# A change to a kernel

A Trainium2 kernel in raw Bass. Each change is traced through the code before it is run; then its result is given, and at the end why.

## The inputs

From the reference program:

~~~python
D_MODEL = 1024
BATCH = 1
SEQ = 256
DEPTH = 1
D_MIX = D_MODEL
HG_WIDTH = D_MIX // 2
HG_DK = 128
HG_DV = 128
HG_HEADS = HG_WIDTH // HG_DV
HG_CHUNK = 64
NSA_WIDTH = D_MIX - HG_WIDTH
NSA_DH = 64
NSA_HEADS = NSA_WIDTH // NSA_DH
NSA_KV_HEADS = 2
NSA_GROUP = NSA_HEADS // NSA_KV_HEADS
CMP_LEN = 32
CMP_STRIDE = 16
SLC_LEN = 64
SLC_TOPK = 16
WIN = 512
Q_BLOCK = 128
PLE_DIM = 256
PEER_HEADS = 8
PEER_NKEYS = 128
PEER_N = PEER_NKEYS * PEER_NKEYS
PEER_DKEY = 256
PEER_TOPK = 16
PEER_TOKEN_BLOCK = 128
EPS = 1e-6
KV_WIDTH = NSA_KV_HEADS * NSA_DH
SPLIT_SIZES = (HG_WIDTH, HG_WIDTH, HG_WIDTH, HG_WIDTH, NSA_WIDTH,
               KV_WIDTH, KV_WIDTH, KV_WIDTH, KV_WIDTH, KV_WIDTH, KV_WIDTH, 3 * NSA_HEADS)
SPLIT_POINTS = tuple(int(v) for v in np.cumsum(SPLIT_SIZES)[:-1])
D_IN = int(sum(SPLIT_SIZES))
DEPTH_2 = 2
SB_HEADS = 8
SB_HEAD_DIM = 64
SB_WIDTH = SB_HEADS * SB_HEAD_DIM
RET_HEADS = 4
RET_HEAD_DIM = 128
RET_WIDTH = RET_HEADS * RET_HEAD_DIM
def setup_inputs(seed=0):
    out = dict(first_inputs(seed))
    for name, value in second_inputs(seed + 1).items():
        if name != "x":
            out[name + "_2"] = value
    return out
def setup_inputs(seed=0):
    import zlib
    import numpy as np
    out = dict(_drawn_inputs(seed))
    spreads = {}
    factors = {'hg_lb_logits': 4.315,
     'hg_out_norm': 3.004,
     'nsa_q_norm': 2.741,
     'nsa_k_norm': 2.976,
     'ple_gate_norm': 8.0,
     'sb_q_gain_2': 8.0,
     'sb_k_gain_2': 8.0,
     'ret_out_gain_2': 7.243,
     'gla_b_alpha_2': 3.708,
     'gla_out_gain_2': 7.808,
     'ffn_norm_g_2': 3.412,
     'ffn_conv_b_2': 8.0}
    for name, (base, spread) in spreads.items():
        noise = np.random.default_rng([zlib.crc32(name.encode()), seed]).standard_normal(out[name].shape)
        drawn = base * np.exp(spread * noise) if base else spread * noise
        out[name] = __import__('jax').numpy.asarray(drawn.astype(out[name].dtype))
    for name, factor in factors.items():
        out[name] = (out[name] * factor).astype(out[name].dtype)
    return out
~~~

## The kernel

This version passes the check below. Parts that the changes do not touch are left out, as marked.

~~~python
from contextlib import ExitStack
import numpy as np
import concourse.bass as bass
from concourse import mybir
F32 = mybir.dt.float32
U32 = mybir.dt.uint32
F32R = mybir.dt.float32r
I32 = mybir.dt.int32
ALU = mybir.AluOpType
ACT = mybir.ActivationFunctionType
X = mybir.AxisListType.X
P = 128
T, D = 256, 1024
TT, KD = T // P, D // P
# ... lines 15 to 21 left out
NH, NG, DH = 8, 2, 64
CMP_LEN, CMP_STRIDE = 32, 16
NCMP = (T - CMP_LEN) // CMP_STRIDE + 1
PH, NK, TOPK = 8, 128, 16
PAIRS = PH * TOPK
HPAIR = 2
UNITS = PH // HPAIR * TT
UROWS = HPAIR * TOPK
PAIR_UNITS = UNITS // TT
SK_ORDER = [0, 1, PAIR_UNITS, PAIR_UNITS + 1] + [c + PAIR_UNITS * tt for c in range(2, PAIR_UNITS) for tt in range(TT)]
GATHER_SLOTS = 8
VALUE_SLOTS = GATHER_SLOTS + 4
DIAGS = 8
EARLY_CASTS = {12: 0, 21: 1, 26: 2}
LATE_CAST = 2
EMBEDDING_TURN, EMBEDDING_AT = (1, 4), ((1, 14), (1, 18))
EMBEDDING_TURN_READ, EMBEDDING_READ = (1, 10), (1, 25)
GATE_STEPS = {2: (0, 0, 0), 5: (0, 0, 2), 8: (0, 0, 1), 11: (0, 1, 0), 14: (0, 1, 2), 17: (0, 1, 1),
              20: (1, 0, 0), 23: (1, 0, 2), 26: (1, 0, 1)}
SCORE_BANKS = 2
LAST_ON_PE = (0, 3, 6)
TOKEN_BANK = (6, 2)
def v_on_pe(u, b):
    return u < UNITS - 1 or b % GATHER_SLOTS in LAST_ON_PE
def value_slot(u, b):
    return b % GATHER_SLOTS if u == UNITS - 1 else (u * UROWS + b) % VALUE_SLOTS
def rows_in_slot(u, b):
    rows_ = [(u_, b_) for u_ in range(u + 1) for b_ in range(UROWS if u_ < u else b)]
    return [row for row in rows_ if value_slot(*row) == value_slot(u, b)]
def pe_rows_before(u, b):
    return u * UROWS + sum(v_on_pe(u, b_) for b_ in range(b))
def vec_rows_before(u, b):
    return u * UROWS + b - pe_rows_before(u, b)
DFF = 2816
FT = DFF // P
FCH = FT // 2
FHALF = 2048
FUNITS = 3 * FCH
HQ, HF, HI, HGT, NQ, NKC, NVC, NKS, NVS, NKW, NVW, NGATE, D_IN1 = (
    0, 512, 1024, 1536, 2048, 2560, 2688, 2816, 2944, 3072, 3200, 3328, 3352)
RING = 3
G_MIX, G_LB, FIRST_ROWS = 0, 8, 16
G_OUT1, G_PLE, G_MIX2, G_FFN2, G_OUT2, G_OUT3 = 16, 24, (32, 40), (48, 56), 64, 72
G_SBQ, G_SBK, G_NQ, G_KC, G_KS, G_KW, G_BAL, G_COLS = 80, 81, 82, 83, 84, 85, 86, 90
G_ROWS, G_ONE = G_COLS - FIRST_ROWS, G_OUT2
CW_ROWS = 4 * FT
C_COLS = {}
_at = 0
for _name, _n in (("ident", P), ("dist", TT * T), ("cbias", TT * NH * NCMP), ("cmask", TT * NCMP),
                  ("cos", TT * 64), ("sin", TT * 64), ("decay", HH * T), ("negstrict", P), ("negones", P),
                  ("sbmask", P), ("causal", CH), ("sel", NH * NCMP), ("blk", NH), ("iota", TOPK)):
# ... lines 73 to 77 left out
def shape_constants():
    c = np.zeros((P, C_WIDTH), np.float32)
    def put(name, a):
        lo, hi = C_COLS[name]
        c[:a.shape[0], lo:hi] = a.reshape(a.shape[0], -1)
# ... lines 83 to 155 left out
PLAN = bank_plan()
def split_plan():
    units, home = [], {}
    places = {"ple_gate_w": (("scores", 0), ("scores", 1), ("state", 0), ("arena", 4)),
# ... lines 160 to 163 left out
              "odd_w_in": (("key", 0), ("up_x", 0), ("up_x", 1)) + (("wX", 0), ("wX", 1), ("mixed", 0)) * 3 + (("wX", 0),),
              "odd_w_out": (("wX", 1), ("wX", 0), ("arena", 0), ("arena", 2))}
    for name, chunks in (("ple_gate_w", 2), ("even_w_in", 7), ("even_w_out", 2), ("odd_w_in", 7), ("odd_w_out", 2)):
        at = 0
# ... lines 168 to 173 left out
MIX_UNITS, MIX_HOME = split_plan()
# ... lines 175 to 199 left out
def two_blocks(nc, a, consts, out):
    with ExitStack() as ctx:
        def sb(name, shape, dt=F32):
            return ctx.enter_context(nc.sbuf_tensor(name, shape, dt))
        def sem(name):
            return ctx.enter_context(nc.semaphore(name))
        h = sb("h", [P, TT, D])
        with ExitStack() as rounded:
            m_lo, m_hi = (rounded.enter_context(nc.sbuf_tensor(n_, [P, KD, T], F32R)) for n_ in ("m_lo", "m_hi"))
        hn = sb("hn", [P, TT, D])
        xT = sb("xT", [P, KD, T])
        with ExitStack() as rounded:
            hi_mixed, hi_proj, hi_arena, hi_state, hi_wX = (rounded.enter_context(nc.sbuf_tensor(*t)) for t in (
                ("hi_mixed", [P, FHALF], F32R),
                ("hi_proj", [P, 7168], F32R),
                ("hi_arena", [P, 8, 1024], F32R),
                ("hi_state", [P, TT * HH * DK + 3 * HH * GLA_DV], F32R),
                ("hi_wX", [P, 2, FHALF], F32R)))
        with ExitStack() as outside_ffn:
            mixed, proj, arena, k2tok, state, wX = (outside_ffn.enter_context(nc.sbuf_tensor(*t, F32)) for t in (
                ("mixed", [P, TT, D]),
                ("proj", [P, 7168]),
                ("arena", [P, 8, 1024]),
                ("k2tok", [P, TT, HH * DK]),
                ("state", [P, 3, HH * GLA_DV]),
                ("wX", [P, 4096])))
        w_hi = [sb(f"w_hi{j}", [P, FHALF], F32R) for j in range(2)]
        w_lo = [sb(f"w_lo{j}", [P, FHALF], F32R) for j in range(2)]
        x_hi, x_lo = (sb(n_, [P, KD, T], F32R) for n_ in ("x_hi", "x_lo"))
        g_hi, g_lo = (sb(n_, [P, FT, T], F32R) for n_ in ("g_hi", "g_lo"))
        conv = sb("conv", [P, 2, 2, T])
        spare = sb("end_of_mixers", [P, 1024])
        with ExitStack() as rounded:
            lo_ring = rounded.enter_context(nc.sbuf_tensor("lo_ring", [P, RING, 4096], F32R))
        ring = sb("ring", [P, RING, 4096])
        hi_key = sb("hi_key", [P, KD * 16], F32R)
        reset = sb("reset", [P, 1024])
        aTm = sb("aTm", [P, HH * TT, P])
        cst = sb("cst", [P, C_WIDTH])
        gcol = sb("gcol", [P, 96])
        cw = sb("cw", [P, 2, CW_ROWS])
        pe_col = sb("pe_col", [P, 2, CMP_LEN])
        w2 = sb("w2", [DH, 2, DH])
        walpha = sb("walpha", [16, 512])
        gaT = sb("gaT", [16, T])
        ss = sb("ss", [P, len(NORMS), 2, TT])
        var = sb("var", [P, len(ROOTS), 32])
        std = sb("std", [P, len(ROOTS), 32])
        rstd = std
        lbw = sb("lbw", [P, 6, HH])
        dec = sb("dec", [P, 2, HH * NCH])
        hid = sb("hid", [DH, 4, NCMP])
        kvc = sb("kvc", [NCMP, 4, DH])
        kcd = sb("kcd", [NCMP, NG, 2, DH])
        kcT = sb("kcT", [P, NG, NCMP])
        cst8 = sb("cst8", [P, 3, TT * NH])
        nmx = sb("nmx", [P, TT * NH, 2])
        sums = sb("sums", [P, TT, 2, NH])
        coef = sb("coef", [P, TT, 3, NH])
        gates = sb("gates", [P, TT, 24])
        routes = sb("routes", [P, UNITS * UROWS], U32)
        dots = sb("dots", [P, UNITS * UROWS])
        gatew = sb("gatew", [P, UNITS * UROWS])
        ps = ctx.enter_context(nc.psum_tensor("ps", [P, 8, 512], F32))
        psf = ps[:].rearrange("p b n -> p (b n)")
# ... lines 265 to 271 left out
        def tokens(lo, n, tt=None):
            v = proj[:].rearrange("p (t n) -> p t n", t=TT)
            return v[:, :, lo:lo + n] if tt is None else v[:, tt, lo:lo + n]
        def pair(turn):
            return psf[:, turn * 1024:(turn + 1) * 1024]
# ... lines 277 to 290 left out
        v_slots += [ring[:, RING_PLACE[CHUNK_AT["peer_wq"] + 3][0], 1024 * j:1024 * j + 1024] for j in range(VALUE_SLOTS - GATHER_SLOTS)]
# ... lines 292 to 341 left out
        u_landed = [sem(f"u_landed{i}") for i in range(GATHER_SLOTS)]
        v_landed = [sem(f"v_landed{i}") for i in range(VALUE_SLOTS)]
        u_used, v_pe_used, v_dve_used, diag_ready, token_ready = map(sem, (
            "u_used", "v_pe_used", "v_dve_used", "diag_ready", "token_ready"))
# ... lines 346 to 360 left out
        for layer in range(2):
            weights[f"up{layer}"] = a["ffn_w_up_2"][layer].rearrange("(k p) (u n) -> p k u n", p=P, u=2)
            weights[f"down{layer}"] = a["ffn_w_down_2"][layer].rearrange("(k p) n -> p k n", p=P)
        def value_landed(u, b):
            return v_landed[value_slot(u, b)], 16 * (len(rows_in_slot(u, b)) + 1)
# ... lines 366 to 375 left out
        rows_on_vector = psf[:, 512 * TILE_BANK["ple", 1]:512 * TILE_BANK["ple", 1] + D]
        def token_tile(tt):
            return psf[:, 512 * TOKEN_BANK[tt]:512 * TOKEN_BANK[tt] + D]
        def chunk_width(name, c):
            return min(512, weights[name].shape[2] - 512 * c)
        def slot(i, of=ring):
# ... lines 382 to 385 left out
                return beside_loaded, 16 * N_BESIDE
            at, side, n, _ = RING_PLACE[i]
            return chunk_loaded[at], 16 * n
        def product_slot(i):
            name, c = CHUNKS[i]
            n = chunk_width(name, c)
            return slot(i)[:, 0:KD * n].rearrange("p (k n) -> p k n", k=KD)
        def query_row(c, k):
            if CHUNK_AT["peer_wq"] + c in BESIDE_RING:
                return query_rows[k // 2][:, 512 * (k % 2):512 * (k % 2) + 512]
            return product_slot(CHUNK_AT["peer_wq"] + c)[:, k, :]
        def mix_weights(j):
            i, half = MIX_UNITS[j]
            name, c = CHUNKS[i]
            n = chunk_width(name, c)
            if MIX_HOME[j][0] == "key":
                place_ = (slice(0, KD), slice(0, n))
            elif by_features_chunk(i):
                place_ = (slice(0, KD), slice(half * n // 2, (half + 1) * n // 2))
            else:
                place_ = (slice(half * KD // 2, (half + 1) * KD // 2), slice(0, n))
            w, lo = (slot(i, t)[:, 0:KD * n].rearrange("p (k n) -> p k n", k=KD)[:, place_[0], place_[1]] for t in (ring, lo_ring))
            kind, at = MIX_HOME[j]
            if kind == "proj":
                return w, lo, hi_proj[:].rearrange("p (t n) -> p t n", t=TT)[:, :, 0:1024].rearrange("p t (k n) -> p t k n", k=2)
            hi = {"key": lambda: hi_key[:], "up_x": lambda: (x_hi, x_lo)[at][:].rearrange("p k t -> p (k t)"),
                  "arena": lambda: hi_arena[:, at:at + 2, :].rearrange("p a n -> p (a n)"),
                  "scores": lambda: hi_proj[:, 2048 + FHALF * at:][:, 0:FHALF],
                  "state": lambda: hi_state[:, TT * HH * DK:][:, 0:FHALF],
                  "turned": lambda: hi_state[:, FHALF * at:][:, 0:FHALF],
                  "mixed": lambda: hi_mixed[:], "wX": lambda: hi_wX[:, at, :]}[kind]()
            return w, lo, hi.rearrange("p (k n) -> p k n", n=w.shape[2])
        def row_of(w, k):
            return w[:, k, :] if len(w.shape) == 3 else w[:, k // 2, k % 2, :]
        def by_features_chunk(i):
            return CHUNK_AT["odd_w_in"] <= i < CHUNK_AT["odd_w_in"] + 3
        def mix_free(j):
            i, half = MIX_UNITS[j]
            if half == 0 and MIX_HOME[j][0] != "key":
                return mix_done, sum(1 for i_, half_ in MIX_UNITS[:j + 1] if half_ == 0 and MIX_HOME[MIX_AT[i_, 0]][0] != "key")
            return chunk_done, i + 1
        def unit_weights(j):
            layer, k = j // FUNITS, j % FUNITS
            if k < 2 * FCH:
                i, lo = CHUNK_AT[f"up{layer}"] + k // 2, FHALF * (k % 2)
            else:
                i, lo = CHUNK_AT[f"down{layer}"] + k - 2 * FCH, 0
            return i, slot(i)[:, lo:lo + FHALF]
        def turned_to(name):
            return x_hi if name.startswith("ffn") else m_hi if name in MIX_TURNS else xT
        def read_out(i):
            turn_, used = PLAN[i]
            return pair_read[turn_], used[turn_] + 1
        def unit_free(j):
            before, k = unit_weights(j - 2)[0], (j - 2) % FUNITS
            if k < 2 * FCH and k % 2 == 0:
                return unit_done, (j - 2) // FUNITS * FCH + k // 2 + 1
# ... lines 443 to 448 left out
        def root_over(heads):
            return root_row[:].unsqueeze(1).broadcast_to((P, heads, T))
        blockctx = ctx.enter_context(nc.Block())
        @blockctx.sync
        def _(sp):
            for tt in range(TT):
                sp.dma_start(h[:, tt, :], a["x"][0, tt * P:(tt + 1) * P, :]).then_inc(x_in[tt], 16)
            for i, (name, c) in enumerate(CHUNKS):
                if i in BESIDE_RING:
                    continue
                if i == CONSTANTS_BEHIND:
                    at = C_COLS["ident"][1]
                    sp.dma_start(cst[:, at:C_WIDTH], consts[:, at:C_WIDTH]).then_inc(consts_in, 16)
                if (name, c) == ("peer_wq", 1):
                    early = weights["peer_wq"][:, :, 1024:1536]
                    sp.wait_ge(cl_o_done, 2)
                    sp.dma_start(grid(query_rows[0], 2, 512), early[:, 0:2, :]).then_inc(beside_loaded, 16)
                    sp.dma_start(grid(query_rows[1], 2, 512), early[:, 2:4, :]).then_inc(beside_loaded, 16)
                    sp.wait_ge(s_done, TT * NH)
                    sp.dma_start(ple_weights, a["ple_proj"][0].rearrange("(k p) n -> p k n", p=P)).then_inc(beside_loaded, 16)
                    sp.wait_ge(tile_turned, 2 * TILE_TURNS.index(("out1", 1)) + 2)
                    sp.dma_start(mixed[:].rearrange("p a (k n) -> p (a k) n", k=2), early[:, 4:8, :]).then_inc(beside_loaded, 16)
                at, _, _, free = RING_PLACE[i]
                if free:
                    sp.wait_ge(chunk_done, free)
                if i == CHUNK_AT["even_w_in"]:
                    sp.wait_ge(v_pe_used, pe_rows_before(UNITS - 1, UROWS) - 1)
                if name.startswith("up"):
                    dst = slot(i)[:].rearrange("p (u k n) -> p u k n", u=2, k=KD)
                    sp.dma_start(dst, weights[name][:, :, :, 256 * c:256 * c + 256].rearrange("p k u n -> p u k n")).then_inc(chunk_loaded[at], 16)
                elif name.startswith("down"):
                    if c % 2 == 0:
                        rows_ = min(4, FT - 2 * c)
                        dst = slot(i)[:, 0:D * rows_].rearrange("p (k n) -> p k n", k=rows_)
                        sp.dma_start(dst, weights[name][:, 2 * c:2 * c + rows_, :]).then_inc(chunk_loaded[at], 16)
                else:
                    n = chunk_width(name, c)
                    sp.dma_start(product_slot(i), weights[name][:, :, 512 * c:512 * c + n]).then_inc(chunk_loaded[at], 16)
            for half_ in range(2):
                at = slice(512 * half_, 512 * half_ + 512)
                sp.wait_ge(*half_added("end", half_))
                sp.dma_start(out[0].rearrange("(t p) d -> p t d", p=P)[:, :, at], h[:, :, at]).then_inc(out_stored, 16)
            sp.wait_ge(out_stored, 32)
        @blockctx.tensor
        def _(pe):
            mm = nc.tensor.matmul
            def turn(name):
                n = TURNS.index(name)
                src = mixed if name.startswith("out") else hn
                pe.wait_ge(src_ready, FULL_TURNS.index(name) + TT)
                for b in range(4):
                    for k in (2 * b, 2 * b + 1):
# ... lines 501 to 561 left out
            def begin(i):
                turn_, used = PLAN[i]
# ... lines 564 to 567 left out
            def by_tokens(i, lo, n, col0):
                w = product_slot(i)
                for tt in range(TT):
                    o = psf[:, 1024 * PLAN[i][0] + 512 * tt + col0:][:, 0:n]
# ... lines 572 to 575 left out
            def by_features(i, tiles, m=P):
                w = product_slot(i)
                for j in range(tiles):
                    o = psf[0:m, 1024 * PLAN[i][0] + T * j:][:, 0:T]
# ... lines 580 to 583 left out
            def split_unit(i, half, steps, last_step, tiles=None):
                j = MIX_AT[i, half]
                _, lo, hi = mix_weights(j)
                turn_name = [m for m in MIX_TURNS if MIX_FIRST[m] <= i][-1]
                pe.wait_ge(mix_hi, scalar_casts(j))
                features, key = by_features_chunk(i), MIX_HOME[j][0] == "key"
                tiles = tiles or (range(1) if key else range(TT))
                for tile in tiles:
                    for step in steps:
                        w, x_ = ((hi, m_hi), (lo, m_hi), (hi, m_lo))[step]
# ... lines 594 to 597 left out
                        for k in range(lo.shape[1]):
                            ends = last_step and step == steps[-1]
                            if features:
                                x_ready(k)
                                m = min(P, w.shape[2])
                                o = psf[0:m, 1024 * PLAN[i][0] + T * (2 * half + tile):][:, 0:T]
                                last = mm(o, w[:, k, tile * P:tile * P + m], x_[:, k, :], start=(step == k == 0), stop=(ends and k == KD - 1))
                            else:
                                k_ = half * KD // 2 + k
                                x_ready(k_)
                                o = psf[:, 1024 * PLAN[i][0] + 512 * tile:][:, 0:512]
                                last = mm(o, x_[:, k_, tile * P:(tile + 1) * P], row_of(w, k), start=(step == k_ == 0),
                                          stop=(ends and k_ == KD - 1), skip_group_check=True)
                if last_step and tiles[-1] == (0 if key else TT - 1):
                    last.then_inc(chunk_done if half or key else mix_done, 1)
# ... lines 613 to 664 left out
            def chunk_adds(n, c, dv, value, add_banks):
# ... lines 666 to 673 left out
                for hd in range(HH):
                    o = psf[:, 512 * add_banks[c][hd * dv // 512] + hd * dv % 512:][:, 0:dv]
# ... lines 676 to 678 left out
            def chunk_outputs(n, dv, q2, value, o_banks, tiles=range(TT)):
                for tt in tiles:
                    for hd in range(HH):
                        o = psf[:, 512 * o_banks[tt][hd * dv // 512] + hd * dv % 512:][:, 0:dv]
# ... lines 683 to 739 left out
            def peer_keys():
                pe.wait_ge(keys_in, 16)
                pe.wait_ge(cols_ready, 2)
                for hc in range(2 * PH):
                    last = nc.tensor.transpose(psf[:, 2048 + hc * P:2048 + (hc + 1) * P], keys_raw[:, hc, :], ident)
# ... lines 745 to 934 left out
            def both_queries(c, bank):
                i1 = CHUNK_AT["peer_wq"] + c
                begin(i1)
                for j in range(2 * HPAIR):
                    for k in range(KD):
                        last = mm(psf[:, 512 * bank + T * j:][:, 0:T], query_row(c, k)[:, j * P:(j + 1) * P], xT[:, k, :],
# ... lines 941 to 989 left out
            pe.wait_ge(sk_read, UNITS)
            for u in range(UNITS):
                if u == PAIR_UNITS:
                    pe.wait_ge(u_used, PAIR_UNITS * UROWS)
                for b in range(UROWS):
# ... lines 995 to 998 left out
                    if v_on_pe(u, b):
# ... lines 1000 to 1002 left out
                        for half_ in range(2):
                            last = mm(ps[:, 4 + 2 * (u // PAIR_UNITS) + half_, :], diags[n % DIAGS], v_slots[value_slot(u, b)][:, 512 * half_:512 * half_ + 512],
                                      start=(u % PAIR_UNITS == b == 0),
                                      stop=(u % PAIR_UNITS == PAIR_UNITS - 1 and pe_rows_before(u, b + 1) == pe_rows_before(u, UROWS)),
                                      skip_group_check=True)
                        last.then_inc(v_pe_used, 1)
                    if (u, b) == (UNITS - 2, 8):
                        for half_ in range(2):
                            expert_turn(0, half_)
                    if u == UNITS - 1 and b in GATE_STEPS:
                        c, half_, step = GATE_STEPS[b]
                        if half_ == step == 0:
                            if c:
                                pe.wait_ge(u_used, UNITS * UROWS)
# ... lines 1017 to 1066 left out
            free = 1 - PLAN[i1 + 6][0]
            def rope_turns(kind):
                pe.wait_ge(qk_ready, 3 + kind)
                if kind == 0:
                    pe.wait_ge(pair_read[free], PLAN[i1 + 7][1][free])
                else:
                    pe.wait_ge(qk_read, 9)
                for j in range(HH):
                    for tt in range(TT):
                        last = nc.tensor.transpose(psf[:, 1024 * free + j * T + tt * P:][:, 0:P],
# ... lines 1077 to 1079 left out
            for c in range(3, 7):
                begin(i1 + c)
                for half in range(2):
                    j = MIX_AT[i1 + c, half]
                    _, lo, hi = mix_weights(j)
# ... lines 1085 to 1087 left out
                    for steps in ((0, 2), (1,)):
                        if steps == (1,):
                            pe.wait_ge(mix_lo, j + 1)
                        for tt in range(TT):
                            o = psf[:, 1024 * PLAN[i1 + c][0] + 512 * tt:][:, 0:512]
                            for step in steps:
                                w, x_ = ((hi, m_hi), (lo, m_hi), (hi, m_lo))[step]
                                for k in range(KD // 2):
                                    k_ = half * KD // 2 + k
                                    last = mm(o, x_[:, k_, tt * P:(tt + 1) * P], row_of(w, k), start=(step == k_ == 0),
# ... lines 1098 to 1110 left out
            for i in range(HH + 1):
                if i == HH - 1:
                    out_turn("out2", 0, sb_read, NH)
                if i < HH:
# ... lines 1115 to 1118 left out
                    o = psf[:, 1024 * free + 512 * (i % 2):][:, 0:T + P]
                    mm(o[:, 0:T], rT[:, 4 + i, 0:P], rT[:, i, :], start=True, stop=True)
                    mm(o[:, T:T + P], rT[:, 4 + i, P:T], rT[:, i, P:T], start=True, stop=True).then_inc(ret_s, 1)
                if i >= 1:
                    u = i - 1
                    pe.wait_ge(ret_d, u + 1)
                    d_ = block(u % 2)[:, 0:T + P]
                    v_ = [tokens(2560 + u * DK, DK, tt) for tt in range(TT)]
                    mm(ps[:, 4, u * DK:(u + 1) * DK], d_[:, 0:P], v_[0], start=True, stop=True)
                    mm(ps[:, 5, u * DK:(u + 1) * DK], d_[:, P:T], v_[0], start=True, stop=False)
                    mm(ps[:, 5, u * DK:(u + 1) * DK], d_[:, T:T + P], v_[1], start=False, stop=True).then_inc(ret_o, 1)
            out_product("even_w_out", "ffn2a", "out2", src_ready, FULL_TURNS.index("out2") + TT)
            def conv_ffn(layer):
                name = "ffn2" + "ab"[layer]
                i1 = CHUNK_AT[f"up{layer}"]
                def up_part(c, u, f, steps, ks):
                    j = FUNITS * layer + 2 * c + u
                    hi, lo = (w[j % 2][:].rearrange("p (k n) -> p k n", k=KD) for w in (w_hi, w_lo))
                    o = psf[:, 1024 * PLAN[i1 + c][0] + 512 * u + T * f:][:, 0:T]
                    for step in steps:
                        w, x_ = ((hi, x_hi), (lo, x_hi), (hi, x_lo))[step]
                        for k in ks:
                            last = mm(o, w[:, k, f * P:(f + 1) * P], x_[:, k, :], start=(step == k == 0 and not c == 0 < f),
                                      stop=(step == (1 if c else 2) and k == KD - 1), skip_group_check=(c == 0))
                    return last
                def down_part(c, tt, half_):
                    j = FUNITS * layer + 2 * FCH + c
                    hi, lo = (w[j % 2][:].rearrange("p (k n) -> p k n", k=2) for w in (w_hi, w_lo))
                    for w, g_ in ((hi, g_hi), (hi, g_lo), (lo, g_hi)):
                        if w is lo and tt == half_ == 0:
                            pe.wait_ge(lo_ready, j + 1)
                        for k in range(2):
                            last = mm(ps[:, 4 + 2 * tt + half_, :], g_[:, 2 * c + k, tt * P:(tt + 1) * P], w[:, k, 512 * half_:512 * half_ + 512],
                                      start=(c == k == 0 and w is hi and g_ is g_hi), stop=(c == FCH - 1 and w is lo and k == 1), skip_group_check=True)
                    return last
                low, high = range(KD // 2), range(KD // 2, KD)
                begin(i1)
                half_ready(name, 0)
                for u in range(2):
                    pe.wait_ge(lo_ready, FUNITS * layer + u + 1)
                    for f in range(2):
                        up_part(0, u, f, (0, 1), low)
                        if u == f == 0:
                            pe.wait_ge(low_ready, 2 * LATE_SCALE.index(name) + 1)
                        up_part(0, u, f, (2,), low)
                    if u == 0:
                        half_turn(name, 1)
                half_ready(name, 1)
                for u in range(2):
                    for f in range(2):
                        up_part(0, u, f, (0, 1), high)
                        if u == f == 0:
                            pe.wait_ge(low_ready, 2 * LATE_SCALE.index(name) + 2)
                        last = up_part(0, u, f, (2,), high)
                        if u == f == 0:
                            root_turn(name)
                    last.then_inc(unit_done if u == 0 else chunk_done, 1)
                for c in range(1, FCH):
                    begin(i1 + c)
                    for u in range(2):
                        j = FUNITS * layer + 2 * c + u
                        pe.wait_ge(hi_ready, j + 1)
                        for f in range(2):
                            up_part(c, u, f, (0, 2), range(KD))
                            if f == 0:
                                pe.wait_ge(lo_ready, j + 1)
                            last = up_part(c, u, f, (1,), range(KD))
                        last.then_inc(unit_done if u == 0 else chunk_done, 1)
                i1 = CHUNK_AT[f"down{layer}"]
                def down_begin(c):
                    begin(i1 + c)
                    pe.wait_ge(hidden_ready, layer * FCH + c + 1)
                    pe.wait_ge(hi_ready, FUNITS * layer + 2 * FCH + c + 1)
                for c in range(FCH - 2):
                    down_begin(c)
                    for tt in range(TT):
                        for half_ in range(2):
                            last = down_part(c, tt, half_)
                    last.then_inc(chunk_done, 1)
                c = FCH - 2
                down_begin(c)
                for tt in range(TT):
                    down_part(c, tt, 0)
                down_part(c, 0, 1)
                down_begin(c + 1)
                for tt in range(TT):
                    last = down_part(c + 1, tt, 0)
                last.then_inc(half_done, 1)
                down_part(c, 1, 1).then_inc(chunk_done, 1)
# ... lines 1208 to 1213 left out
            def key_and_queries(steps, ks, halves=(None, 0, 1)):
                for half_ in halves:
                    key = half_ is None
                    i = i1 if key else i1 + 1
                    j = MIX_AT[i, 0 if key else half_]
                    _, lo, hi = mix_weights(j)
                    pe.wait_ge(mix_lo, j + 1)
                    for tile in range(1 if key else 2):
                        m = 16 if key else P
                        o = psf[0:m, 1024 * PLAN[i][0] + (0 if key else T * (2 * half_ + tile)):][:, 0:T]
                        for step in steps:
                            w, x_ = ((hi, m_hi), (lo, m_hi), (hi, m_lo))[step]
                            for k in ks:
                                last = mm(o, w[:, k, tile * P:tile * P + m], x_[:, k, :], start=(step == k == tile == 0),
# ... lines 1228 to 1248 left out
            for n in range(1, 7):
# ... lines 1250 to 1266 left out
                if n == 1:
                    pe.wait_ge(small_in, 32)
                    pe.wait_ge(*read_out(i1))
                    for hd in range(HH):
                        last = mm(psf[:, 4 * 512 + T * hd:][:, 0:T], walpha[:, hd * DK:(hd + 1) * DK], gaT[:], start=True, stop=True)
# ... lines 1272 to 1282 left out
        def _(act):
# ... lines 1284 to 1319 left out
            def gate_sigmoid(c, tt):
                src, k = pair(PLAN[CHUNK_AT["ple_gate_w"] + c][0]), ROOTS.index("ple")
# ... lines 1322 to 1333 left out
            def turn(name):
                n, g = TURNS.index(name), TURN_GAIN[name]
                for b in (1, 3):
                    act.wait_ge(turn_done, 4 * n + b + 1)
                    for k in (2 * b, 2 * b + 1):
                        col = G_ONE if g is None else g + k
# ... lines 1340 to 1342 left out
            def mix_cast(j, *first):
# ... lines 1344 to 1350 left out
                w, _, hi = mix_weights(j)
                if MIX_HOME[j][0] == "proj":
                    w = w.rearrange("p (t k) n -> p t k n", t=TT)
                do(hi, w, ACT.Copy).then_inc(mix_hi, 1)
            def chunk(i):
                act.wait_ge(chunk_done, i + 1)
                return pair(PLAN[i][0]).rearrange("p (t n) -> p t n", t=TT)
            def copy_tokens(i, col, n=512):
                src = chunk(i)
                do(tokens(col, n), src[:, :, 0:n], ACT.Copy).then_inc(pair_read[PLAN[i][0]], 1)
# ... lines 1361 to 1375 left out
            lo, hi = C_COLS["ident"]
            act.dma_start(cst[:, lo:hi], consts[:, lo:hi]).then_inc(ident_in, 16)
# ... lines 1378 to 1411 left out
            do(wX[:, 2048:4096], psf[:, 2048:4096], ACT.Copy).then_inc(loadT_ready, 1)
# ... lines 1413 to 1436 left out
            def tile_turn(name, tt, halves):
                n, bank, g = TILE_TURNS.index((name, tt)), TILE_BANK[name, tt], TURN_GAIN[name]
                for half_ in halves:
                    act.wait_ge(tile_turned, 2 * n + half_ + 1)
                    for k in range(4 * half_, 4 * half_ + 4):
                        col = G_ONE if g is None else g + k
# ... lines 1443 to 1461 left out
            def token_copied(tt):
                act.wait_ge(tile_src, TILE_TURNS.index(("peer", tt)) + 1)
                if tt == 1:
                    act.wait_ge(pair_read[1], PLAN[CHUNK_AT["ple_proj"] + 1][1][1])
# ... lines 1466 to 1518 left out
            def logits_exp(u):
                part = slice(u * UROWS, (u + 1) * UROWS)
                act.wait_ge(idx_ready, u + 1)
                do(gatew[:, part], gatew[:, part], ACT.Exp).then_inc(best_exp, 1)
            def head_gelu(u, hd):
                part = slice(u * UROWS + hd * TOPK, u * UROWS + (hd + 1) * TOPK)
# ... lines 1525 to 1534 left out
            for c, bank in ((2, 2), (3, 0)):
                query(c, psf[:, 512 * bank:512 * bank + 1024])
# ... lines 1537 to 1544 left out
            for u in range(UNITS):
                for b in range(UROWS):
# ... lines 1547 to 1551 left out
                    if u == UNITS - 2 and b in EARLY_CASTS:
                        mix_cast(MIX_AT[CHUNK_AT["ple_gate_w"], 0] + EARLY_CASTS[b], (idx_ready, UNITS))
                    if (u, b) == (UNITS - 1, LATE_CAST):
                        mix_cast(MIX_AT[CHUNK_AT["ple_gate_w"], 0] + 3, (u_used, UNITS * UROWS))
                    if (u, b) == (UNITS - 1, 0):
# ... lines 1557 to 1560 left out
                    if (u, b) == (UNITS - 2, 14):
                        expert_copy(0)
                    if u == UNITS - 1 and b == 24:
                        sqrt_table("ple")
                        expert_square(0)
                    if b == 8 and u + 1 < UNITS:
                        logits_exp(u + 1)
                    if b == 18 and u + 1 < UNITS:
                        head_gelu(u + 1, 0)
                    if v_on_pe(u, b):
# ... lines 1571 to 1574 left out
                        do(diags[n % DIAGS], ident, ACT.Copy, scale=gatew[:, u * UROWS + b:u * UROWS + b + 1]).then_inc(diag_ready, 1)
# ... lines 1576 to 1587 left out
            def copy_scaled(i, col, kind, name):
# ... lines 1589 to 1592 left out
                last.then_inc(pair_read[PLAN[i][0]], 1)
            for c in range(2):
                act.wait_ge(chunk_done, i1 + c + 1)
                gate_sigmoid(c, 1).then_inc(pair_read[PLAN[i1 + c][0]], 1)
# ... lines 1597 to 1622 left out
            free = 1 - PLAN[i1 + 6][0]
# ... lines 1624 to 1669 left out
            def conv_ffn(layer):
                name, j = "ffn2" + "ab"[layer], FUNITS * layer
# ... lines 1672 to 1689 left out
                for k in range(2 * FCH + 2, FUNITS):
                    cast(j + k)
            def cast(j):
# ... lines 1693 to 1697 left out
                do(w_hi[j % 2][:], w, ACT.Copy).then_inc(hi_ready, 1)
# ... lines 1699 to 1739 left out
            for tt in range(TT):
                act.wait_ge(cl_o_done, 2 + tt + 1)
                do(block(6 + tt), psf[:, 2048 + 1024 * tt:2048 + 1024 * (tt + 1)], ACT.Square).then_inc(gla_sq, 1)
# ... lines 1743 to 1751 left out
        def _(dve):
# ... lines 1753 to 1783 left out
            def tile_turn(name, tt):
                n, bank, g = TILE_TURNS.index((name, tt)), TILE_BANK[name, tt], TURN_GAIN[name]
                dve.wait_ge(tile_turned, 2 * n + 1)
                for k in range(4):
                    col = G_ONE if g is None else g + k
# ... lines 1789 to 1806 left out
            def turn(name):
                n, g = TURNS.index(name), TURN_GAIN[name]
                for b in (0, 2):
                    dve.wait_ge(turn_done, 4 * n + b + 1)
                    for k in (2 * b, 2 * b + 1):
                        col = G_ONE if g is None else g + k
# ... lines 1813 to 1822 left out
            def half_low(name, half_):
# ... lines 1824 to 1826 left out
                hi, lo = (x_hi, x_lo) if name.startswith("ffn") else (m_hi, m_lo)
                for k in range(4 * half_, 4 * half_ + 4):
                    ins = v.scalar_tensor_tensor(lo[:, k, :], ps[:, turn_bank(name, k // 2), (k % 2) * T:(k % 2 + 1) * T],
                                                 gcol[:, g + k:g + k + 1], hi[:, k, :].bitcast(F32), ALU.mult, ALU.subtract)
# ... lines 1831 to 1838 left out
            def residual(name, turn_name, first_unit):
                i1 = CHUNK_AT[name]
                for c in range(2):
# ... lines 1842 to 1848 left out
                    v.tensor_tensor(o, o, pair(PLAN[i1 + c][0]).rearrange("p (t n) -> p t n", t=TT), ALU.add)\
                        .then_inc(pair_read[PLAN[i1 + c][0]], 1)
            def split(j):
                w = unit_weights(j)[1]
                dve.wait_ge(hi_ready, j + 1)
                v.tensor_tensor(w_lo[j % 2][:], w, w_hi[j % 2][:].bitcast(F32), ALU.subtract).then_inc(lo_ready, 1)
            def mix_split(j):
                w, lo, hi = mix_weights(j)
                if MIX_HOME[j][0] == "proj":
                    w, lo = (x.rearrange("p (t k) n -> p t k n", t=TT) for x in (w, lo))
                if j in VECTOR_CASTS:
# ... lines 1860 to 1862 left out
                    link(v.tensor_copy(hi, w))
                else:
                    dve.wait_ge(mix_hi, scalar_casts(j))
                v.tensor_tensor(lo, w, hi.bitcast(F32), ALU.subtract).then_inc(mix_lo, 1)
# ... lines 1867 to 1874 left out
            def over(ap, shape):
                return ap.unsqueeze(len(shape) - 1).broadcast_to(shape)
            def chunk_decays():
# ... lines 1878 to 1882 left out
                v.tensor_tensor(grid(block(2), HH, T), grid(pair(PLAN[i1 + 2][0]), HH, T), root_over(HH), ALU.mult)\
                    .then_inc(pair_read[PLAN[i1 + 2][0]], 1)
# ... lines 1885 to 1892 left out
            def tails_of_chunks():
                cum = grid(block(4), HH * NCH, CH)
                end = cum[:, :, CH - 1:CH].broadcast_to((P, HH * NCH, CH))
# ... lines 1896 to 1899 left out
            def chunk_masked(n, a_bank):
                dve.wait_ge(cl_a_done, n + 1)
                for cc in range(2):
                    part = slice(CH * cc, CH * cc + CH)
                    mask = cview("causal").bitcast(I32)[part].unsqueeze(1).broadcast_to((CH, HH * TT, CH))
                    ins = v.copy_predicated(aTm[part, :, part], mask, grid(ps[part, a_bank, :], HH * TT, CH))
                ins.then_inc(cl_a_ready, 1)
            def chunk_state(n, c, dv, add_banks):
                dve.wait_ge(cl_add_done, 3 * n + c + 1)
                for hd in range(HH):
                    new = psf[:, 512 * add_banks[c][hd * dv // 512] + hd * dv % 512:][:, 0:dv]
# ... lines 1911 to 1967 left out
            for g in range(NG):
                hs = slice(g * NH // NG, (g + 1) * NH // NG)
                val = ps[0:NH * NCMP, 3, T + g * DH:T + (g + 1) * DH].unsqueeze(1).broadcast_to((NH * NCMP, NH // NG, DH))
# ... lines 1971 to 2009 left out
            def hg_cumulated():
# ... lines 2011 to 2013 left out
                mid = cum[:, :, CH // 2 - 1:CH // 2].broadcast_to((P, HH * NCH, CH))
# ... lines 2015 to 2042 left out
            def compressed_weights():
                dve.wait_ge(cs_exp, 1)
                for tt in range(TT):
                    m = grid(cview("cmask"), TT, NCMP)[:, tt, :].unsqueeze(1).broadcast_to((P, NH, NCMP))
# ... lines 2047 to 2054 left out
            def shift(u):
# ... lines 2056 to 2059 left out
                d_ = grid(cview("dist"), TT, T)[:, tt, 0:nk].unsqueeze(1).broadcast_to((P, 2, nk))
# ... lines 2061 to 2148 left out
            best_v, best_i = (grid(small[:, 192 + UROWS * j:192 + UROWS * (j + 1)], HPAIR, TOPK) for j in range(2))
            place, pick = (small[:, 256 + 64 * j:320 + 64 * j] for j in range(2))
            halves = [small[:, 384 + UROWS * j:384 + UROWS * (j + 1)] for j in range(3)]
# ... lines 2152 to 2167 left out
            def best_keys(u, hd):
# ... lines 2169 to 2172 left out
                link(v.tensor_tensor(grid(grid(cand, HPAIR, TOPK * TOPK)[:, hd, :], TOPK, TOPK), over(top_v[:, 2 * hd, :], (P, TOPK, TOPK)),
                                     top_v[:, 2 * hd + 1, :].unsqueeze(1).broadcast_to((P, TOPK, TOPK)), ALU.add))
# ... lines 2175 to 2178 left out
            def places(u):
                bi = small[:, 192 + UROWS:192 + 2 * UROWS].bitcast(U32)
                v.tensor_scalar(halves[0].bitcast(U32), bi, 4, None, ALU.logical_shift_right)
                v.tensor_scalar(halves[1].bitcast(U32), bi, 15, None, ALU.bitwise_and)
                logits = grid(gatew[:, u * UROWS:(u + 1) * UROWS], HPAIR, TOPK)
                link(v.tensor_tensor(logits, best_v, best_v[:, :, 0:1].broadcast_to((P, HPAIR, TOPK)), ALU.subtract))
# ... lines 2185 to 2188 left out
                link(v.tensor_tensor(grid(onehot, 2 * UROWS, TOPK), cview("iota").unsqueeze(1).broadcast_to((P, 2 * UROWS, TOPK)),
                                     over(place, (P, 2 * UROWS, TOPK)), ALU.is_equal))
            def route(u):
                hot = onehot.rearrange("p (h k j) -> p h k j", h=2 * HPAIR, k=TOPK)
                link(v.tensor_tensor(hot, hot, top_f.unsqueeze(2).broadcast_to((P, 2 * HPAIR, TOPK, TOPK)), ALU.mult))
                link(v.tensor_reduce(pick, grid(onehot, 2 * UROWS, TOPK), X, ALU.add))
                pick4 = pick.rearrange("p (h c k) -> p h c k", h=HPAIR, c=2)
                link(v.scalar_tensor_tensor(grid(halves[2], HPAIR, TOPK), pick4[:, :, 0, :], float(NK), pick4[:, :, 1, :], ALU.mult, ALU.add))
                v.tensor_copy(routes[:, u * UROWS:(u + 1) * UROWS], halves[2]).then_inc(idx_ready, 1)
            def products(u, lo, n):
                for b in range(u * UROWS + lo, u * UROWS + lo + n):
                    row = arena[:, b % GATHER_SLOTS, :]
                    dve.wait_ge(u_landed[b % GATHER_SLOTS], 16 * (b // GATHER_SLOTS + 1))
                    v.scalar_tensor_tensor(row, row, 1.0, token_tile(u // PAIR_UNITS), ALU.mult, ALU.mult,
                                           accum_out=dots[:, b:b + 1]).then_inc(u_used, 1)
            def best_shares(u):
                w_ = gatew[:, u * UROWS:(u + 1) * UROWS]
# ... lines 2206 to 2211 left out
            def head_weights(u, hd):
                part = slice(u * UROWS + hd * TOPK, u * UROWS + (hd + 1) * TOPK)
                dve.wait_ge(gelu_done, HPAIR * u + hd + 1)
                v.tensor_tensor(gatew[:, part], gatew[:, part], dots[:, part], ALU.mult).then_inc(weights_ready, 1)
            def weighted_row(u, b):
                n = vec_rows_before(u, b)
                dve.wait_ge(*value_landed(u, b))
                dve.wait_ge(weights_ready, HPAIR * u + b // TOPK + 1)
                if n:
                    dve.wait_ge(v_dve_used, n)
                else:
                    dve.wait_ge(token_ready, TT + 1)
                ends = n + 1 == vec_rows_before(u, UROWS)
                v.scalar_tensor_tensor(h[:, 1, :] if ends else rows_on_vector, v_slots[value_slot(u, b)], gatew[:, u * UROWS + b:u * UROWS + b + 1],
                                       rows_on_vector, ALU.mult, ALU.add).then_inc(v_dve_used, 1)
            def expert_sum(tt):
                u = PAIR_UNITS * (tt + 1) - 1
                dve.wait_ge(v_pe_used, pe_rows_before(u, UROWS))
                if vec_rows_before(u, UROWS):
                    dve.wait_ge(v_dve_used, vec_rows_before(u, UROWS))
                for at in (slice(0, D),) if tt == 0 else (slice(0, 512), slice(512, D)):
                    v.tensor_tensor(h[:, tt, at], h[:, tt, at], psf[:, 2048 + D * tt:][:, at], ALU.add).then_inc(h_ready, 1)
# ... lines 2234 to 2251 left out
            def both_rows(u, lo, n):
                for b in range(lo, lo + n):
                    if u + 1 < UNITS:
# ... lines 2255 to 2280 left out
            for u in range(UNITS):
                more, after_ = u + 2 < UNITS, u + 1 < UNITS
# ... lines 2283 to 2297 left out
                if u == UNITS - 2:
# ... lines 2299 to 2308 left out
                if u == UNITS - 2:
# ... lines 2310 to 2317 left out
                if u == UNITS - 2:
                    mix_split(gate + 1)
                both_rows(u, 22, 5)
                if u == UNITS - 2:
# ... lines 2322 to 2366 left out
            def rope(tt, kind):
# ... lines 2368 to 2370 left out
                x_, o, t_ = (x.rearrange("p (h e d) -> p h e d", h=HH, e=2) for x in (
                    tokens(1536 + 512 * kind, 512, tt), rot[:, tt, at], rot_sin[:, tt, at]))
                cos, sin = (grid(cview(n_), TT, 64)[:, tt, :].unsqueeze(1).broadcast_to(shape) for n_ in ("cos", "sin"))
                v.tensor_tensor(t_[:, :, 0, :], x_[:, :, 1, :], sin, ALU.mult)
                v.tensor_tensor(t_[:, :, 1, :], x_[:, :, 0, :], sin, ALU.mult)
                v.tensor_tensor(o[:, :, 0, :], x_[:, :, 0, :], cos, ALU.mult)
                link(v.tensor_tensor(o[:, :, 1, :], x_[:, :, 1, :], cos, ALU.mult))
# ... lines 2378 to 2383 left out
            free, gate = 1 - PLAN[i1 + 6][0], tokens(3072, 512)
# ... lines 2385 to 2388 left out
            strict = cview("sbmask").unsqueeze(1).broadcast_to((P, 2, P))
# ... lines 2390 to 2420 left out
            for i in range(HH):
# ... lines 2422 to 2425 left out
                s_ = psf[:, 1024 * free + 512 * (i % 2):][:, 0:W]
# ... lines 2427 to 2439 left out
            v.tensor_tensor(mixed[:, :, 512:1024].rearrange("p t (h d) -> p t h d", h=HH), block(4).rearrange("p (t h d) -> p t h d", t=TT, h=HH),
                            grid(r, TT, HH).unsqueeze(3).broadcast_to((P, TT, HH, DK)), ALU.mult).then_inc(src_ready, 1)
# ... lines 2442 to 2450 left out
            def conv_ffn(layer):
                name, j = "ffn2" + "ab"[layer], FUNITS * layer
# ... lines 2453 to 2457 left out
                for c in range(FCH):
                    dve.wait_ge(unit_done, layer * FCH + c + 1)
                    u_, v_ = (grid(pair(PLAN[i1 + c][0])[:, 512 * m:512 * m + 512], 2, T) for m in range(2))
# ... lines 2461 to 2479 left out
                    v.tensor_tensor(v_scaled, v_, root_over(2), ALU.mult).then_inc(pair_read[PLAN[i1 + c][0]], 1)
# ... lines 2481 to 2484 left out
                for k in range(2 * FCH + 2, FUNITS):
# ... lines 2486 to 2511 left out
            v.tensor_tensor(gaT[:], pair(PLAN[i1][0])[0:16, 0:T], root_row[0:16, :], ALU.mult).then_inc(pair_read[PLAN[i1][0]], 1)
            dve.wait_ge(chunk_done, i1 + 2)
            v.scalar_tensor_tensor(grid(block(0), HH, T), grid(pair(PLAN[i1 + 1][0]), HH, T), DK ** -0.5, root_over(HH), ALU.mult, ALU.mult)\
                .then_inc(pair_read[PLAN[i1 + 1][0]], 1)
            mix_split(odd + 4)
            dve.wait_ge(alpha_done, 1)
            for hd in range(HH):
                ins = v.tensor_scalar(block(1)[:, hd * T:(hd + 1) * T], psf[:, 2048 + T * hd:2048 + T * (hd + 1)],
# ... lines 2520 to 2543 left out
            normed, result = (x.rearrange("p (t h d) -> p t h d", t=TT, h=HH) for x in (block(4, 2), psf[:, 2048:4096]))
# ... lines 2545 to 2563 left out
            residual("odd_w_out", "ffn2b", FUNITS)
            conv_ffn(1)
        @blockctx.gpsimd
        def _(pool):
# ... lines 2568 to 2605 left out
            def route_of(u, b):
                return bass.IndirectOffsetOnAxis(ap=routes[:, u * UROWS + b:u * UROWS + b + 1], axis=0)
            def gather_u(u, b):
                n = u * UROWS + b
                if n >= GATHER_SLOTS:
                    pool.wait_ge(u_used, n - GATHER_SLOTS + 1)
                pool.indirect_dma_start(arena[:, b % GATHER_SLOTS, :], None, a["peer_u"][0], route_of(u, b))\
                    .then_inc(u_landed[b % GATHER_SLOTS], 16)
            def gather_v(u, b):
                held = rows_in_slot(u, b)
                if held:
                    if v_on_pe(*held[-1]):
                        pool.wait_ge(v_pe_used, pe_rows_before(*held[-1]) + 1)
                    else:
                        pool.wait_ge(v_dve_used, vec_rows_before(*held[-1]) + 1)
                pool.indirect_dma_start(v_slots[value_slot(u, b)], None, a["peer_v"][0], route_of(u, b))\
                    .then_inc(v_landed[value_slot(u, b)], 16)
            pool.wait_ge(idx_ready, 1)
            for b in range(UROWS):
                gather_u(0, b)
            pool.wait_ge(chunk_done, CHUNK_AT["peer_wq"] + 3)
            for u in range(UNITS):
                if u + 1 < UNITS:
                    pool.wait_ge(idx_ready, u + 2)
                for b in range(UROWS):
                    if u + 1 < UNITS:
                        gather_u(u + 1, b)
                    if (u, b) == (0, len(query_rows)):
                        pool.wait_ge(sk_done, UNITS - TT)
                    if (u, b) == (0, len(query_rows) + 1):
                        pool.wait_ge(sk_done, UNITS)
# ... lines 2637 to 2657 left out
~~~

## The check

Each version is built for the chip and then run in the instruction-level simulator with its race detector on. The run must end, and the outputs must be finite and agree with the reference within bounds. A version can fail by a data race, a semaphore race, a deadlock, NaN or inf, wrong values, a read of memory that it has not written, or a refusal by the build. The simulator fills memory that was never written with NaN and refuses most reads of bytes that still belong to an earlier tile.

## Change 1, to the kernel above

~~~diff
--- before.py
+++ after.py
@@ -225,7 +225,8 @@
                 ("wX", [P, 4096])))
         w_hi = [sb(f"w_hi{j}", [P, FHALF], F32R) for j in range(2)]
         w_lo = [sb(f"w_lo{j}", [P, FHALF], F32R) for j in range(2)]
-        x_hi, x_lo = (sb(n_, [P, KD, T], F32R) for n_ in ("x_hi", "x_lo"))
+        x_both = sb("x_both", [P, KD, 2, T], F32R)
+        x_hi, x_lo = (x_both[:, :, n_, :] for n_ in range(2))
         g_hi, g_lo = (sb(n_, [P, FT, T], F32R) for n_ in ("g_hi", "g_lo"))
         conv = sb("conv", [P, 2, 2, T])
         spare = sb("end_of_mixers", [P, 1024])
@@ -408,7 +409,7 @@
             kind, at = MIX_HOME[j]
             if kind == "proj":
                 return w, lo, hi_proj[:].rearrange("p (t n) -> p t n", t=TT)[:, :, 0:1024].rearrange("p t (k n) -> p t k n", k=2)
-            hi = {"key": lambda: hi_key[:], "up_x": lambda: (x_hi, x_lo)[at][:].rearrange("p k t -> p (k t)"),
+            hi = {"key": lambda: hi_key[:], "up_x": lambda: x_both[:, at * KD // 2:(at + 1) * KD // 2].rearrange("p k s t -> p (k s t)"),
                   "arena": lambda: hi_arena[:, at:at + 2, :].rearrange("p a n -> p (a n)"),
                   "scores": lambda: hi_proj[:, 2048 + FHALF * at:][:, 0:FHALF],
                   "state": lambda: hi_state[:, TT * HH * DK:][:, 0:FHALF],
@@ -1141,6 +1142,13 @@
                             last = mm(o, w[:, k, f * P:(f + 1) * P], x_[:, k, :], start=(step == k == 0 and not c == 0 < f),
                                       stop=(step == (1 if c else 2) and k == KD - 1), skip_group_check=(c == 0))
                     return last
+                def up_high(c, u, f):
+                    hi = w_hi[(FUNITS * layer + 2 * c + u) % 2][:].rearrange("p (k n) -> p k n", k=KD)
+                    o = psf[:, 1024 * PLAN[i1 + c][0] + 512 * u + T * f:][:, 0:T]
+                    for x_ in (x_hi, x_lo):
+                        mm(o, hi[:, 0, f * P:(f + 1) * P], x_[:, 0, :], start=(x_ is x_hi), stop=False)
+                    for k in range(1, KD):
+                        mm(o.unsqueeze(1).broadcast_to((P, 2, T)), hi[:, k, f * P:(f + 1) * P], x_both[:, k], start=False, stop=False)
                 def down_part(c, tt, half_):
                     j = FUNITS * layer + 2 * FCH + c
                     hi, lo = (w[j % 2][:].rearrange("p (k n) -> p k n", k=2) for w in (w_hi, w_lo))
@@ -1179,7 +1187,7 @@
                         j = FUNITS * layer + 2 * c + u
                         pe.wait_ge(hi_ready, j + 1)
                         for f in range(2):
-                            up_part(c, u, f, (0, 2), range(KD))
+                            up_high(c, u, f)
                             if f == 0:
                                 pe.wait_ge(lo_ready, j + 1)
                             last = up_part(c, u, f, (1,), range(KD))
~~~

### Trace

1. The hunks, in order.
 - Allocation: two `[P, KD, T]` F32R tensors become one `x_both` of `[P, KD, 2, T]`; `x_hi` and `x_lo` become views `x_both[:, :, n_, :]`.
 - `mix_weights`, home "up_x": the operand becomes `x_both[:, at * KD // 2:(at + 1) * KD // 2]`, flattened.
 - New `up_high(c, u, f)`: two matmuls for k = 0, then one matmul per k = 1..7 whose moving operand is `x_both[:, k]` and whose output is `o` broadcast to `(P, 2, T)`.
 - The call in `for c in range(1, FCH)`: `up_part(c, u, f, (0, 2), range(KD))` becomes `up_high(c, u, f)`. No semaphore is touched.

2. Space. The old pair took 2 × 8 × 256 × 4 = 16,384 bytes per partition; the new tensor takes 8 × 2 × 256 × 4 = 16,384. Later tensors keep their offsets, so nothing grows.

3. Do the bytes still suit the tensors that share this region? Measured from the start of `mixed`: `mixed` is 0-8 KiB, `proj` 8-36 KiB, `arena` 36-68 KiB. The four `w_hi`/`w_lo` tensors, 8 KiB each, fill 0-32 KiB, so `x_both` lies at 32-48 KiB. Formerly `x_hi` k = 0..3 was 32-36 (tail of `proj`), k = 4..7 was 36-40 (arena slot 0), and `x_lo` was 40-48 (slots 1 and 2). Now k occupies 32 + 2k: its first KiB is hi, its second lo. So `x_hi` k = 2, 3 move into arena slot 0, and k = 4..7 into slots 1 and 2.

4. Which reader of the arena could still be live? `odd_w_out` has homes `("arena", 0)` at 36-44 KiB and `("arena", 2)` at 44-52 KiB for its second chunk, and the half turn of "ffn2b" comes near that chunk. `x_hi` of half 0 previously touched only the `proj` tail; now k = 2, 3 touch 36-40. Before the change `x_lo` of half 0 (40-44) already overlapped the same unit's home, and `half_low` must read the transposes in PSUM to write it. TensorE matmuls complete in program order, as the Trainium skill's TensorE page states, so transposes issued after that unit's matmuls order both the ScalarE and the VectorE writes. The place where `half_turn(name, 0)` is issued, in `out_product`, is left out. The printed lines neither show nor exclude an overlap; this stays a residual risk, not a finding.

5. The same for `x_hi` of half 1, k = 4..7, now at 40-48 KiB, against `("arena", 2)` at 44-52. `half_turn(name, 1)` is printed inside `conv_ffn`, after `begin(i1)` and after the first half's products, hence behind every `odd_w_out` matmul on TensorE. The copies that follow its transposes are therefore behind those reads.

6. "up_x" homes. For at = 0 the slice is k = 0..3 with both s: 4 × 2 × 256 = 2048 elements at 32-40 KiB. For at = 1 it is k = 4..7 at 40-48 KiB. These are exactly the old bytes of `x_hi` and `x_lo`. Flattening `p k s t` is legal because the slice is contiguous, and the final `hi.rearrange("p (k n) -> p k n", n=w.shape[2])` gets 2048 elements as before.

7. Is "ffn2a" finished with those bytes when the odd casts write them? Formerly at = 0 overwrote hi and at = 1 overwrote lo; now each overwrites half of both. The last up unit reads lo inside `up_high` and hi in `up_part(c, u, f, (1,), range(KD))`, and only that last matmul increments `chunk_done`. No separate event ever announced that lo alone was finished within the last unit. A wait covering the unit covers both. The cast's own wait is in left-out lines.

8. Other uses of the names. `turned_to` returns `x_hi`, and printed users index it as `[:, k, :]`, including `hi[:, k, :].bitcast(F32)` and `lo[:, k, :]` in `half_low`. With n_ fixed, each such slice is 256 contiguous elements. The old `(x_hi, x_lo)[at][:].rearrange("p k t -> p (k t)")` could not have flattened the new view, and it was replaced. `x_ is x_hi` in `up_high` compares the same Python object, so start is true once, for hi.

9. Were `x_lo` bytes written before `up_high` reads them? `up_high` runs for c = 1..10. At c = 0 TensorE has already passed `pe.wait_ge(low_ready, 2 * LATE_SCALE.index(name) + 1)` and `+ 2`. `hi_ready` at j + 1 is waited right before the f loop, so `w_hi[j % 2]` is ready; j in `up_high` is the same expression.

10. Operand sizes. `x_both[:, k]` is `[128, 2, 256]`, 512 moving columns, which is the limit on the TensorE page. The output pattern is 2 × 256 with step 0 on the middle dim: it names 256 fp32 columns, at 512u + 256f, inside one bank. The partition dim stays dim 0. The DMA rule against naming a destination twice concerns DMA, not TensorE.

11. Flags and written-bits, for c = 1, u = 0, f = 0. At k = 0, hi, start clears the bank's bits and sets columns 0-255; lo with start False adds. At k = 1 every bit is set, so each of the 512 streamed columns should add: column t gets w·hi then, 256 columns later, w·lo. With f = 1, start clears bits of the whole bank, f = 0's included, but f = 0 has ended by then with step 1's stop at k = 7. Last trip c = 10, u = 1, f = 1 is the same. Keeping k = 0 apart is needed, since a start over a repeated output would not add its second visit.

12. Does one matmul add twice into the same element? The PSUM page says a matmul without `first_mm` adds where the bit is set, element by element, and the TensorE page says one column streams per cycle. By that, the second visit adds onto the first's result. The Trainium skill does not say outright what happens when one matmul names an output twice. If old values were read for all 512 columns before any write, the hi products of k = 1..7 would vanish and the values would be grossly wrong. This is the central uncertainty.

13. Totals if it adds: hi·hi and hi·lo over k = 0..7, then lo·hi from step (1,), as before. Only the order of summation differs, an fp32 rounding matter.

14. Weighing. The layout, flags, waits and sizes hold on the printed lines. The riskiest access is the step-0 output, supported by the per-element accumulate rule with bits set by the k = 0 pair (`start=(x_ is x_hi)`). The next risk is the moved `x_hi` half 0 over arena slot 0. The forecast is a narrow pass; if it fails, wrong values from the repeated output are likeliest.

Verdict before the run: it passes the check (chance of passing: 56 in 100).

### Result

The version was refused by the build.

~~~text
AssertionError: Matmult output 0 (ps): the access pattern [[4096, 128], [0, 2], [1, 256]] ([step, count] pairs, steps in elements) names some elements more than once. No semaphore wait can go between two writes of one instruction, and bass does not define which of them stays (an accumulating DMA loses additions). Name each element once, or split the instruction into several, each waiting for the one before to complete.
  line 493, in two_blocks: @blockctx.tensor
  line 1220, in _: conv_ffn(0)
  line 1190, in conv_ffn: up_high(c, u, f)
  line 1151, in up_high: mm(o.unsqueeze(1).broadcast_to((P, 2, T)), hi[:, k, f * P:(f + 1) * P], x_both[:, k], start=False, stop=False)
~~~

## Why change 1 failed

Another version passed the same check. Against the failing version (the hunks that bear on the fault; 4 others are left out):

~~~diff
--- before.py
+++ after.py
@@ -1142,13 +1143,6 @@
                             last = mm(o, w[:, k, f * P:(f + 1) * P], x_[:, k, :], start=(step == k == 0 and not c == 0 < f),
                                       stop=(step == (1 if c else 2) and k == KD - 1), skip_group_check=(c == 0))
                     return last
-                def up_high(c, u, f):
-                    hi = w_hi[(FUNITS * layer + 2 * c + u) % 2][:].rearrange("p (k n) -> p k n", k=KD)
-                    o = psf[:, 1024 * PLAN[i1 + c][0] + 512 * u + T * f:][:, 0:T]
-                    for x_ in (x_hi, x_lo):
-                        mm(o, hi[:, 0, f * P:(f + 1) * P], x_[:, 0, :], start=(x_ is x_hi), stop=False)
-                    for k in range(1, KD):
-                        mm(o.unsqueeze(1).broadcast_to((P, 2, T)), hi[:, k, f * P:(f + 1) * P], x_both[:, k], start=False, stop=False)
                 def down_part(c, tt, half_):
                     j = FUNITS * layer + 2 * FCH + c
                     hi, lo = (w[j % 2][:].rearrange("p (k n) -> p k n", k=2) for w in (w_hi, w_lo))
@@ -1187,7 +1181,7 @@
                         j = FUNITS * layer + 2 * c + u
                         pe.wait_ge(hi_ready, j + 1)
                         for f in range(2):
-                            up_high(c, u, f)
+                            up_part(c, u, f, (0, 2), range(KD))
                             if f == 0:
                                 pe.wait_ge(lo_ready, j + 1)
                             last = up_part(c, u, f, (1,), range(KD))
~~~

The build rejects the output operand of the new matmul in `up_high`. There, `o` is `psf[:, ...][:, 0:T]`, 256 columns, and `o.unsqueeze(1).broadcast_to((P, 2, T))` puts a dimension of step 0 and count 2 in front of them. The message prints the result as `[[4096, 128], [0, 2], [1, 256]]`: per partition 512 positions are walked over only 256 elements, so each is named twice, once for the hi columns of `x_both[:, k]` and once for the lo columns.

The call chain in the message is `conv_ffn(0)`, then `up_high(c, u, f)`. By the printed loops the first such call has c = 1, u = 0, f = 0. The two matmuls at k = 0 use plain `o` and are accepted; the one at k = 1 is the first with a repeated output. The rule that decides the case comes from the message: name each element once, since no wait can stand between two writes of one instruction.

The repair deletes `up_high` and calls `up_part(c, u, f, (0, 2), range(KD))` again: sixteen matmuls instead of nine, each with a 256-column output named once, hi and lo accumulating through separate instructions. That removes the repeated output itself rather than hiding it from the check.

On a chip. The build refuses this version, so no program exists and nothing reaches a chip.

The trace in hindsight. Step 10 had the operand in hand: "2 × 256 with step 0 on the middle dim". It closed the point with "The DMA rule against naming a destination twice concerns DMA, not TensorE". That treats the absence of a TensorE rule as permission. The DMA page's reason, that no semaphore wait can go between two writes of one DMA, applies just as well to one matmul.

Step 12 reached the right spot, but asked only what values a repeated output would give and leaned on the element-by-element add rule, which does not cover one instruction visiting an element twice. Step 11 had already assumed the double add ("each of the 512 streamed columns should add") from the bits alone. The possibility of a refusal never entered step 14, which named wrong values as the likeliest failure. The printed `broadcast_to((P, 2, T))` on an output, against 256 columns of `o`, shows the repetition before any run.

Step 5 is loose: `half_turn(name, 1)` sits under `if u == 0`, so it follows the products of u = 0 only. Its conclusion is unaffected. The overlap left open in step 4 was not run in this version, since the build refused it.

To carry over. When a change broadcasts or adds a step-0 dimension to a matmul's output so as to accumulate twice in one instruction, compare the positions walked with the distinct elements: the builder refuses an output that names an element more than once.
